# Attention scores issued by head pairs, with the job order, output shares and HGRN key-value products rearranged to match

A Trainium2 kernel in raw Bass, reviewed for correctness before it was run.

## The reference

~~~python
import jax, jax.numpy as jnp
from jax import lax
import numpy as np
D_MODEL = 1024
BATCH = 1
SEQ = 512
DEPTH = 1
D_MIX = D_MODEL
D_HGRN = D_MIX // 2
HGRN_HEAD_DIM = 128
HGRN_HEADS = D_HGRN // HGRN_HEAD_DIM
HGRN_CHUNK = 64
D_ATTN = D_MIX - D_HGRN
ATTN_HEAD_DIM = 64
ATTN_HEADS = D_ATTN // ATTN_HEAD_DIM
DILATED_PATTERNS = ((128, 1), (512, 4), (2048, 16))
D_IN_PROJ = 4 * D_HGRN + 3 * D_ATTN
N_EXPERTS = 32
TOP_K = 4
D_EXPERT = D_MODEL
SWIGLU_ALPHA = 1.702
SWIGLU_LIMIT = 7.0
MOE_BLOCK = 128
NORM_EPS = 1e-6
kernel_name = 'hymba_hgrn2_dilated_moe_block'
def _rmsnorm(x, g):
    xf = x.astype(jnp.float32)
    r = lax.rsqrt(jnp.mean(xf * xf, axis=-1, keepdims=True) + NORM_EPS)
    return (xf * r).astype(x.dtype) * g
def _head_rmsnorm(o, g, n_heads):
    B, S, W = o.shape
    of = o.astype(jnp.float32).reshape(B, S, n_heads, W // n_heads)
    of = of * lax.rsqrt(jnp.mean(of * of, axis=-1, keepdims=True) + NORM_EPS)
    return of.reshape(B, S, W).astype(o.dtype) * g
def _hgrn2(q, f_logit, v, lb):
    B, S, H, K = q.shape
    C = HGRN_CHUNK
    NC = S // C
    f = lb + (1.0 - lb) * jax.nn.sigmoid(f_logit)
    log_f = jnp.log(f)
    k = 1.0 - f
    def to_chunks(t):
        return t.reshape(B, NC, C, H, t.shape[-1]).transpose(1, 0, 3, 2, 4)
    causal = jnp.tril(jnp.ones((C, C), dtype=bool))
    def step(state, inp):
        qc, kc, vc, gc = inp
        b = jnp.cumsum(gc, axis=2)
        o_inter = jnp.einsum('bhtk,bhkv->bhtv', qc * jnp.exp(b), state)
        diff = b[:, :, :, None, :] - b[:, :, None, :, :]
        decay = jnp.exp(jnp.where(causal[:, :, None], diff, -jnp.inf))
        scores = jnp.einsum('bhtk,bhsk,bhtsk->bhts', qc, kc, decay)
        o_intra = jnp.einsum('bhts,bhsv->bhtv', scores, vc)
        b_last = b[:, :, -1:, :]
        new_state = (jnp.exp(b_last[:, :, 0, :])[..., None] * state
                     + jnp.einsum('bhsk,bhsv->bhkv', kc * jnp.exp(b_last - b), vc))
        return new_state, o_inter + o_intra
    V = v.shape[-1]
    s0 = jnp.zeros((B, H, K, V), jnp.float32)
    _, o = lax.scan(step, s0, (to_chunks(q), to_chunks(k), to_chunks(v), to_chunks(log_f)))
    return o.transpose(1, 0, 3, 2, 4).reshape(B, S, H * V)
def _dilated_pattern(q, k, v, window, dil):
    B, S, H, Dh = q.shape
    blk = window // dil
    span = dil * blk
    L = -(-S // span) * span
    M = L // dil
    nb = M // blk
    def to_classes(t):
        t = jnp.pad(t, ((0, 0), (0, L - S), (0, 0), (0, 0)))
        return t.reshape(B, M, dil, H, Dh).transpose(0, 2, 1, 3, 4).reshape(B, dil, nb, blk, H, Dh)
    def with_prev(t):
        prev = jnp.pad(t, ((0, 0), (0, 0), (1, 0), (0, 0), (0, 0), (0, 0)))[:, :, :-1]
        return jnp.concatenate([prev, t], axis=3)
    qc = to_classes(q)
    kw = with_prev(to_classes(k))
    vw = with_prev(to_classes(v))
    s = jnp.einsum('brnqhd,brnkhd->brnhqk', qc, kw) * (Dh ** -0.5)
    qi = jnp.arange(blk)[:, None]
    ki = jnp.arange(2 * blk)[None, :]
    dist = qi + blk - ki
    band = (dist >= 0) & (dist <= blk)
    has_prev = (jnp.arange(nb) > 0)[:, None, None] | (ki >= blk)[None]
    mask = band[None] & has_prev
    s = jnp.where(mask[None, None, :, None], s, -jnp.inf)
    m = jnp.max(s, axis=-1, keepdims=True)
    p = jnp.exp(s - m)
    den = jnp.sum(p, axis=-1)
    den_q = jnp.transpose(den, (0, 1, 2, 4, 3))
    o = jnp.einsum('brnhqk,brnkhd->brnqhd', p, vw) / den_q[..., None]
    lse = jnp.transpose(m[..., 0], (0, 1, 2, 4, 3)) + jnp.log(den_q)
    def from_classes(t):
        t = t.reshape((B, dil, M) + t.shape[4:])
        t = jnp.moveaxis(t, 1, 2)
        return t.reshape((B, L) + t.shape[3:])[:, :S]
    return from_classes(o), from_classes(lse)
def _dilated_mixture(q, k, v):
    outs = []
    lses = []
    for window, dil in DILATED_PATTERNS:
        o_p, lse_p = _dilated_pattern(q, k, v, window, dil)
        outs.append(o_p)
        lses.append(lse_p)
    wts = jax.nn.softmax(jnp.stack(lses, axis=0), axis=0)
    return jnp.sum(jnp.stack(outs, axis=0) * wts[..., None], axis=0)
def _clamped_swiglu(u):
    glu = jnp.minimum(u[..., ::2], SWIGLU_LIMIT)
    lin = jnp.clip(u[..., 1::2], -SWIGLU_LIMIT, SWIGLU_LIMIT)
    return glu * jax.nn.sigmoid(SWIGLU_ALPHA * glu) * (lin + 1.0)
def _moe(h, router_w, router_b, w_up, b_up, w_down, b_down):
    N, D = h.shape
    NK = N * TOP_K
    logits = (h @ router_w + router_b).astype(jnp.float32)
    top_vals, top_idx = lax.top_k(logits, TOP_K)
    gates = jax.nn.softmax(top_vals, axis=-1)
    flat_e = top_idx.reshape(-1)
    flat_tok = jnp.arange(NK, dtype=jnp.int32) // TOP_K
    order = jnp.argsort(flat_e)
    sorted_e = flat_e[order]
    sorted_tok = flat_tok[order]
    counts = jnp.bincount(flat_e, length=N_EXPERTS)
    padded = (counts + MOE_BLOCK - 1) // MOE_BLOCK * MOE_BLOCK
    pad_end = jnp.cumsum(padded)
    pad_start = pad_end - padded
    start = jnp.cumsum(counts) - counts
    dest = pad_start[sorted_e] + jnp.arange(NK, dtype=jnp.int32) - start[sorted_e]
    R = NK + N_EXPERTS * MOE_BLOCK
    NB = R // MOE_BLOCK
    xbuf = jnp.zeros((R, D), h.dtype).at[dest].set(h[sorted_tok])
    block_e = jnp.clip(jnp.searchsorted(pad_end, jnp.arange(NB) * MOE_BLOCK, side='right'),
                       0, N_EXPERTS - 1)
    def expert_block(args):
        xb, e = args
        u = xb @ w_up[e] + b_up[e]
        return _clamped_swiglu(u) @ w_down[e] + b_down[e]
    ybuf = lax.map(expert_block, (xbuf.reshape(NB, MOE_BLOCK, D), block_e)).reshape(R, D)
    y = ybuf[dest] * gates.reshape(-1)[order][:, None].astype(ybuf.dtype)
    return jnp.zeros((N, D), h.dtype).at[sorted_tok].add(y)
def setup_inputs(seed: int = 0) -> dict:
    key = jax.random.key(seed)
    ks = jax.random.split(key, 16)
    f32 = jnp.float32
    nrm = lambda k, shape, scale: jax.random.normal(k, shape, f32) * scale
    return {
        'x': jax.random.normal(ks[0], (BATCH, SEQ, D_MODEL), f32),
        'norm1_g': 1.0 + nrm(ks[1], (DEPTH, D_MODEL), 0.02),
        'w_in': nrm(ks[2], (DEPTH, D_MODEL, D_IN_PROJ), D_MODEL ** -0.5),
        'hgrn_lb_logits': nrm(ks[3], (DEPTH + 1, D_HGRN), 0.5),
        'hgrn_norm_g': 1.0 + nrm(ks[4], (DEPTH, D_HGRN), 0.02),
        'attn_norm_g': 1.0 + nrm(ks[5], (DEPTH, D_ATTN), 0.02),
        'w_out': nrm(ks[6], (DEPTH, D_MIX, D_MODEL), D_MIX ** -0.5),
        'norm2_g': 1.0 + nrm(ks[7], (DEPTH, D_MODEL), 0.02),
        'router_w': nrm(ks[8], (DEPTH, D_MODEL, N_EXPERTS), D_MODEL ** -0.5),
        'router_b': nrm(ks[9], (DEPTH, N_EXPERTS), 0.01),
        'w_up': nrm(ks[10], (DEPTH, N_EXPERTS, D_MODEL, 2 * D_EXPERT), D_MODEL ** -0.5),
        'b_up': nrm(ks[11], (DEPTH, N_EXPERTS, 2 * D_EXPERT), 0.01),
        'w_down': nrm(ks[12], (DEPTH, N_EXPERTS, D_EXPERT, D_MODEL), D_EXPERT ** -0.5),
        'b_down': nrm(ks[13], (DEPTH, N_EXPERTS, D_MODEL), 0.01),
        'final_norm_g': 1.0 + nrm(ks[14], (D_MODEL,), 0.02),
    }
def reference(x, norm1_g, w_in, hgrn_lb_logits, hgrn_norm_g, attn_norm_g, w_out, norm2_g,
              router_w, router_b, w_up, b_up, w_down, b_down, final_norm_g):
    B, S, D = x.shape
    f32 = jnp.float32
    lb_all = jnp.cumsum(jax.nn.softmax(hgrn_lb_logits.astype(f32), axis=0), axis=0)
    splits = [D_HGRN, 2 * D_HGRN, 3 * D_HGRN, 4 * D_HGRN, 4 * D_HGRN + D_ATTN, 4 * D_HGRN + 2 * D_ATTN]
    for l in range(DEPTH):
        h = _rmsnorm(x, norm1_g[l])
        proj = h @ w_in[l]
        hq, hf, hi, hg, aq, ak, av = jnp.split(proj, splits, axis=-1)
        lb = lb_all[l].reshape(HGRN_HEADS, HGRN_HEAD_DIM)
        to_h = lambda t: t.astype(f32).reshape(B, S, HGRN_HEADS, HGRN_HEAD_DIM)
        o_a = _hgrn2(to_h(hq), to_h(hf), to_h(hi), lb).astype(x.dtype)
        o_a = _head_rmsnorm(o_a, hgrn_norm_g[l], HGRN_HEADS) * jax.nn.silu(hg)
        to_a = lambda t: t.astype(f32).reshape(B, S, ATTN_HEADS, ATTN_HEAD_DIM)
        o_b = _dilated_mixture(to_a(aq), to_a(ak), to_a(av)).reshape(B, S, D_ATTN).astype(x.dtype)
        o_b = _head_rmsnorm(o_b, attn_norm_g[l], ATTN_HEADS)
        x = x + jnp.concatenate([o_a, o_b], axis=-1) @ w_out[l]
        h2 = _rmsnorm(x, norm2_g[l]).reshape(B * S, D)
        x = x + _moe(h2, router_w[l], router_b[l], w_up[l], b_up[l], w_down[l], b_down[l]).reshape(B, S, D)
    return _rmsnorm(x, final_norm_g)
_drawn_inputs = setup_inputs
def setup_inputs(seed=0):
    import zlib
    import numpy as np
    out = dict(_drawn_inputs(seed))
    spreads = {}
    factors = {'hgrn_norm_g': 3.163, 'b_up': 8.0, 'b_down': 8.0, 'final_norm_g': 2.872}
    for name, (base, spread) in spreads.items():
        noise = np.random.default_rng([zlib.crc32(name.encode()), seed]).standard_normal(out[name].shape)
        drawn = base * np.exp(spread * noise) if base else spread * noise
        out[name] = __import__('jax').numpy.asarray(drawn.astype(out[name].dtype))
    for name, factor in factors.items():
        out[name] = (out[name] * factor).astype(out[name].dtype)
    return out
~~~

## The kernel before

This version passed the check below.

Parts that the change does not touch are left out, as marked.

~~~python
import math
from contextlib import ExitStack
import numpy as np
import concourse.bass as bass
from concourse import mybir
F32 = mybir.dt.float32
F32R = mybir.dt.float32r
I32 = mybir.dt.int32
ALU = mybir.AluOpType
ACT = mybir.ActivationFunctionType
AX = mybir.AxisListType
P = 128
SEQ = 512
TT = SEQ // P
D = 1024
DK = D // P
HALF = D // 2
HH = 4
AH = 8
DH = HALF // AH
CH = 32
NCH = SEQ // CH
NE = 32
TOPK = 4
NF = 2 * D
EPS = 1e-6
ALPHA = 1.702
LIMIT = 7.0
SILU_LIMIT = ALPHA * LIMIT / (1.0 + math.exp(-ALPHA * LIMIT))
PATTERNS = ((128, 1), (512, 4), (2048, 16))
MAXX = 16
NEG = -1e30
RAW = 12
SPL = 6
UPC = DK
DNC = DK // 2
NC = UPC + DNC
PH = P // 2
PAIRS = (NE - 4) // 2
SMALLS = (NE - 2) // 2
def shape_constants():
# ... lines 42 to 49 left out
    for delta in range(TT - 1, -1, -1):
# ... lines 51 to 54 left out
        blocks.append(np.where(count > 0, np.log(np.maximum(count, 1)) * DH ** 0.5, NEG))
    cols["pairs"] = np.concatenate(blocks, 1)
    cols["chunk_causal"] = ((p // CH == f // CH) & (p <= f)) * 1.0
    cols["chunk_go"] = np.broadcast_to((np.arange(SEQ) % CH != 0)[None, :], (P, SEQ)) * 1.0
    cols["tile_go"] = np.broadcast_to((np.arange(TT * NE) % NE != 0)[None, :], (P, TT * NE)) * 1.0
    cols["free"] = np.concatenate([p >= 2, np.where(p < 2, p, 0)], 1) * 1.0
# ... lines 61 to 69 left out
def hybrid_moe_block(nc, x, norm1_g, w_in, lb_logits, hgrn_g, attn_g, w_out, norm2_g, router_w,
# ... lines 71 to 75 left out
    normed_dram = nc.dram_tensor("normed_rows", (SEQ + P, D), F32, kind="Internal").ap()
    acc_dram = nc.dram_tensor("residual_rows", (SEQ + P, D), F32, kind="Internal").ap()
    ctx = ExitStack()
    with ctx:
        sems = {}
        def S(name):
            if name not in sems:
                sems[name] = ctx.enter_context(nc.semaphore(name))
# ... lines 84 to 90 left out
        CW = max(b for _, b in where.values())
        C = at("shape_consts", [P, CW])
# ... lines 93 to 104 left out
        CNT = at("counts_i", [P, 2 * MAXX + 8], I32)
# ... lines 106 to 109 left out
        X = at("x_rows", [P, TT, D])
        ht0 = top[0]
        HT = at("h_T", [P, DK, SEQ])
# ... lines 113 to 115 left out
        F = at("f_T", [P, HH, SEQ])
        K = at("k_T", [P, HH, SEQ])
        Q = at("q_T", [P, HH, SEQ])
        g0 = top[0]
        G = at("gate_T", [P, HH, SEQ])
        v0 = top[0]
        V = at("v_rows", [P, TT, HALF])
        AQ = at("aq_T", [P, 4, SEQ])
        AK = at("ak_T", [P, 4, SEQ])
        AV = at("av_rows", [P, TT, HALF])
        oa0 = top[0]
        OA = at("attn_rows", [P, TT, HALF])
        rw_sb = at("router_w_sb", [P, DK, NE])
        hg0 = top[0]
        QE = at("q_mid", [P, 2, SEQ])
        KE = at("k_mid", [P, 2, SEQ])
        QB = at("q_start", [P, 2, SEQ])
        KD = at("k_end", [P, 2, SEQ])
        B = at("log_decay", [P, SEQ])
        DD = at("decay_to_mid", [P, SEQ])
        DE = at("decay_to_end", [P, SEQ])
        KDT = at("k_end_rows", [P, 2, TT, P])
        A = at("intra_T", [P, 2, TT, P])
        ST = at("states", [P, NCH, P])
        R = at("o_norm", [P, SEQ])
        RM = at("o_mean", [P, SEQ])
        RN = at("o_newton", [P, SEQ])
        SQ = at("o_sq", [P, SEQ])
        vec_rows = at("vec_rows", [24, P])
        HX = over("h_high", [P, DK, SEQ], ht0, F32R)
        HL = over("h_low", [P, DK, SEQ], shared, F32R)
        WPH = over("w_in_high", [P, 4, DK, P], wb0, F32R)
        WPL = over("w_in_low", [P, 4, DK, P], wb0 + 16384, F32R)
        WPR = over("w_in_raw", [P, 2, DK, P], oa0)
        XN = over("x_scaled", [P, TT, D], fk0)
        junk = over("x_sq", [P, D], g0)
        ZR = over("zero_rows", [P, D], hg0)
        E = over("scores", [P, 2, 1280], fk0)
        PTs = over("probs_T", [P, 2, 1280], fk0 + 10240)
        osq = over("attn_sq", [P, TT, DH], fk0 + 20480)
        assert fk0 + 20480 + 1024 <= g0
        H2T = HT[:, 0:HH, :].rearrange("p k s -> p (k s)").rearrange("p (b k m) -> p b k m", b=2, m=P)
# ... lines 158 to 160 left out
        LG = over("router_work", [P, 8, TT * NE], oa0)
        assert v0 + 20480 + 12288 <= oa0 and oa0 + 8192 <= hg0
        top[0] = hg0
        end = top[0] + 46 * 1024 + 512
        assert end <= nc.sbuf_usable_end, (end, nc.sbuf_usable_end)
        slot_at = [(hg0 if n < 6 else fk0 - 6 * 8192 if n < 9 else fk0 - RAW * 8192) + n * 8192 for n in range(RAW)]
        raw = [over(f"w_raw{n}", [P, NF], slot_at[n]) for n in range(RAW)]
        wl = [over(f"w_low{n}", [P, NF], slot_at[n], F32R) for n in range(RAW)]
# ... lines 169 to 172 left out
        XG = at("gathered", [P, D])
# ... lines 174 to 176 left out
        GL = at("glu", [P, D])
        LN = at("lin", [P, D])
        SG = at("sig", [P, D])
# ... lines 180 to 183 left out
        Y = at("y_rows", [P, D])
        BSU = at("bias_sel_up", [64, P], F32R)
        BSD = at("bias_sel_down", [64, P], F32R)
        BSU2 = at("bias_sel_up_half", [64, P], F32R)
        BSD2 = at("bias_sel_down_half", [64, P], F32R)
        ID = at("expert_ids", [P, NE + 1], I32)
        ES = at("bias_row_at", [64, NE + 1])
        small_row = at("small_row", [P, NE])
        IDXG = at("gather_rows", [P, 1], I32)
        IDXS = at("scatter_rows", [P, 1], I32)
        assert top[0] <= fk0 - 3 * 8192
        SEL = over("slot_sel", [P, TT, P], y0)
        FU = over("up_fold", [P, NF], gl0 + 4096, F32R)
        FY = over("down_fold", [P, D], y0, F32R)
        FM = over("fold", [P, P], fm0, F32R)
# ... lines 199 to 201 left out
        TA = over("turn_sel", [P, TOPK, TT, P], gl0 + 4096)
        TB = over("turn_vals", [P, TOPK, TT, NE, 2], gl0)
        TW = over("turn_work", [P, TOPK, TT, NE], al0)
        TP = over("turn_pos_work", [P, TOPK, TT, NE], al0 + 2048)
        XF = over("final_rows", [P, TT, D], shared)
        GF = over("final_g_rows", [P, D], shared + 16384)
        YF = over("final_out", [P, TT, D], shared + 16384 + 4096)
        PS = ctx.enter_context(nc.psum_tensor("psum", [P, 8, 512], F32))
# ... lines 210 to 217 left out
        ssa, ra = small[:, 96:128], small[:, 128:160]
        dec = small[:, 160:192]
        rtmp = small[:, 192:224]
        top8 = small[:, 224:256].rearrange("p (t n) -> p t n", n=8)
        rt = small[:, 256:264].rearrange("p (a t) -> p a t", t=TT)
        itf = small[:, 264:280]
        warm = small[:, 280:283]
        key_col, rank, is_small, place = (small[0:NE, 112 + n:113 + n] for n in range(4))
        key_row, diag, perm = LG[:, 6, 0:NE], LG[:, 6, NE:2 * NE], LG[:, 6, 2 * NE:3 * NE + 1]
        twice = LG[:, 1, 0:2 * NE]
        turn_pos = small[:, 96:112]
        counts = small[:, 288:320]
        jobs = [("vec",)] + [("hT", k) for k in range(DK)]
        for g in ("f", "q", "v"):
            jobs += [(g, j) for j in range(4)]
        BETWEEN = ("g", "aq", "ak", "av")
        for h in range(HH):
            g = BETWEEN[h]
            kv = [("kv", h, j) for j in range(4)]
            jobs += [("kdT", h), ("sc", h)] + ([(g, 0)] + kv if g != "av" else kv + [(g, 0)])
            jobs += [(g, 1), ("o", h), (g, 2), ("ss", h), (g, 3)]
        jobs += [("qk", 0, i) for i in range(TT)]
        for h in range(AH):
            if h + 1 < AH:
                jobs += [("qk", h + 1, i) for i in range(TT)]
            jobs += [("xa", n) for n in ([h - 1] if 1 <= h < AH - 1 else [])]
            jobs += [("pt", h, c) for c in range(3)] + [("pv", h)]
        LATE_SHARES = (2 * TT - 2, 2 * TT - 1)
        jobs += [("xa", n) for n in LATE_SHARES]
        jobs += [("oT", j) for j in range(4)]
        for i in range(TT + 2):
            jobs += [("x2", i, n) for n in range(2) if i < TT]
            jobs += [("h2T", i - 1, n) for n in range(2) if 1 <= i <= TT]
            jobs += [("lg", i - 2) for _ in range(1) if i >= 2]
        jobs += [("pos",)]
        number = {name: n for n, name in enumerate(jobs)}
        uses = [len([n for n in range(len(jobs)) if n % 8 == b]) for b in range(8)]
        bank_full = [S(f"bank_full{b}") for b in range(8)]
        bank_free = [S(f"bank_free{b}") for b in range(8)]
        def bank(*name):
            return PS[:, number[name] % 8, :]
        def full(eng, *name):
            n = number[name]
            eng.wait_ge(bank_full[n % 8], n // 8 + 1)
        def freed(eng, *name):
            n = number[name]
            eng.wait_ge(bank_free[n % 8], n // 8 + 1)
        def free_sem(*name):
            return bank_free[number[name] % 8]
        def full_sem(*name):
            return bank_full[number[name] % 8]
        GROUPS = {"f": 1, "g": 3, "q": 0, "v": 2, "aq": 4, "ak": 5, "av": 6}
        GORDER = ["f", "q", "v", "g", "aq", "ak", "av"]
        def used(eng, c):
            g = GORDER[c // 4]
            full(eng, g, 3 if g in ("v", "av") else c % 4)
        KB = {0: 0, 1: 512, 3: 896, 2: 1024}
        EOFF = [128 * i * (i + 1) // 2 for i in range(TT)]
        U = PS[:, 0:4, :]
        Yp = PS[:, 4:6, :]
        T = PS[:, 6:8, :].rearrange("p b (k m) -> p (b k) m", m=P)
# ... lines 279 to 292 left out
        class Chunks:
# ... lines 294 to 301 left out
            def starts(self, n):
                return self.off + n if self.mul == 0 else NC + n
        CHUNKS = [("up", c) for c in range(UPC)] + [("down", c) for c in range(DNC)]
        FIRST = Chunks(0, 0, 0)
        SECOND = Chunks(0, 0, UPC)
        END = Chunks(0, 0, UPC + NC * (NE - 1))
        THIRD = Chunks(0, 0, UPC + NC)
        LAST = Chunks(0, 0, UPC + NC * (NE - 2))
# ... lines 310 to 320 left out
        LAST_A = use_x(NE)
        OVER = LAST_A + 1
        block = ctx.enter_context(nc.Block())
        @block.sync
        def _(sp):
# ... lines 326 to 347 left out
            for n in range(2):
                sp.dma_start(Wb[:, n, :, :], w_out[:, n * 512:(n + 1) * 512].rearrange("(k p) n -> p k n", p=P)
                             ).then_inc(S(f"w_out{n}"), 16)
            sp.dma_start(X[:, :, :], xv).then_inc(S("x_again"), 16)
            def load(q, n, m, e):
                kind, c = CHUNKS[n]
                if q.starts(m) >= RAW:
                    sp.wait_ge(chunk_used, q.count(m, 1 - RAW))
                if kind == "up":
                    src = w_up[bass.ds(e, 1), c * P:(c + 1) * P, :].rearrange("e p n -> p (e n)")
                    dst = raw[q.slot(m, RAW)][:, :]
                else:
                    src = w_down[bass.ds(e, 1), 2 * c * P:2 * (c + 1) * P, :].rearrange("e (p t) n -> p (e t n)", t=2)
                    dst = raw[q.slot(m, RAW)][:, :]
                sp.dma_start(dst, src).then_inc(raw_landed[q.slot(m, RAW)], 16)
            def step(q, e_up, e_down, first=0):
                for n in range(first, NC):
                    e = e_up if n < UPC else e_down
                    if e is not None:
                        load(q, n, n if e_up is not None else n - UPC, e)
            freed(sp, "o", HH - 1)
            for n in range(6):
                load(FIRST, n, n, 0)
            sp.wait_ge(S("attn_read"), AH)
            sp.dma_start(G2[:, :], norm2_g.to_broadcast([P, D])).then_inc(S("g2_in"), 16)
            sp.dma_start(bias_raw[0:NE, 0:NF], b_up).then_inc(S("bias_in"), 16)
# ... lines 374 to 473 left out
        def hgrn_exps(act, h):
# ... lines 475 to 483 left out
            act.activation(QB[:, b, :], B[:, :], ACT.Exp).then_inc(S("exps"), 1)
            act.activation(dec[:, NCH * b:NCH * (b + 1)], B[:, CH - 1::CH], ACT.Exp).then_inc(S("exps"), 1)
        @block.scalar
        def _(act):
# ... lines 488 to 723 left out
        def _(dve):
# ... lines 725 to 781 left out
            def chunked(ap):
                return ap.rearrange("p (c s) -> p c s", s=CH)
            def decays(h):
                if h == 0:
                    dve.wait_ge(S("log_f"), HH)
                else:
                    dve.wait_ge(S("exps"), 5 * h)
                link(dve.tensor_tensor_scan(B[:, :], cst("chunk_go"), F[:, h, :], 0.0, ALU.mult, ALU.add))
                bc = chunked(B[:, :])
                mid = bc[:, :, CH // 2 - 1:CH // 2].broadcast_to([P, NCH, CH])
                end = bc[:, :, CH - 1:CH].broadcast_to([P, NCH, CH])
                dve.tensor_tensor(chunked(DE[:, :]), end, bc, ALU.subtract).then_inc(S("decays"), 1)
                dve.tensor_tensor(chunked(DD[:, :]), bc, mid, ALU.subtract).then_inc(S("decays"), 1)
# ... lines 795 to 807 left out
            for h in range(HH):
# ... lines 809 to 817 left out
                for j in range(4):
                    full(dve, "kv", h, j)
                if h:
                    full(dve, "o", h - 1)
                for c in range(1, NCH):
                    kv = bank("kv", h, (c - 1) % 4)[:, (c - 1) // 4 * P:(c - 1) // 4 * P + P]
                    if c == 1:
                        ins = dve.tensor_copy(ST[:, 1, :], kv)
                    else:
                        ins = dve.scalar_tensor_tensor(ST[:, c, :], ST[:, c - 1, :],
                                                       dec[:, NCH * b + c - 1:NCH * b + c], kv, ALU.mult, ALU.add)
                    if c >= NCH - 4:
                        last = {NCH - 4: 3, NCH - 3: 0, NCH - 2: 1, NCH - 1: 2}[c]
                        ins.then_inc(free_sem("kv", h, last), 1)
                        if c < NCH - 1:
                            freed(dve, "kv", h, last)
                    else:
                        link(ins)
                if h + 1 < HH:
# ... lines 837 to 852 left out
                if h == 0:
                    gate(3)
                else:
                    freed(dve, "g", h)
                if h + 1 < HH:
                    w_low(19 + 4 * h)
            def masked_max(h):
                for i in range(TT):
                    full(dve, "qk", h, i)
                    n = TT * (h % 2) + i
                    if h >= 2:
                        full(dve, "pt", h - 2, 2)
                    dve.tensor_tensor_reduce(E[:, h % 2, EOFF[i]:EOFF[i] + P * (i + 1)], bank("qk", h, i)[:, 0:P * (i + 1)],
                                             cst("pairs")[:, (TT - 1 - i) * P:], 1.0, -3e38, ALU.add, ALU.max,
                                             mx[:, n:n + 1]).then_inc(free_sem("qk", h, i), 1)
                    freed(dve, "qk", h, i)
                    dve.tensor_scalar(nmx[:, n:n + 1], mx[:, n:n + 1], -DH ** -0.5, None, ALU.mult
                                      ).then_inc(S("neg_max"), 1)
            def add_share(*name):
                i, n = (name[1] // 2, name[1] % 2) if name[0] == "xa" else name[1:]
                full(dve, *name)
                dve.tensor_tensor(X[:, i, n * 512:(n + 1) * 512], X[:, i, n * 512:(n + 1) * 512], bank(*name), ALU.add
                                  ).then_inc(free_sem(*name), 1)
            masked_max(0)
            for h in range(AH):
                if h + 1 < AH:
                    masked_max(h + 1)
                if 1 <= h < AH - 1:
                    if h == 1:
                        dve.wait_ge(S("x_again"), 16)
                    add_share("xa", h - 1)
                full(dve, "pt", h, 1)
                if h >= 2:
                    full(dve, "pv", h - 2)
                dve.tensor_copy(PTs[:, h % 2, 512:1024], bank("pt", h, 1)).then_inc(free_sem("pt", h, 1), 1)
                dve.wait_ge(S("probs"), TT * (h + 1))
                b = TT * (h % 2)
                link(dve.reciprocal(rden[:, b:b + TT], den[:, b:b + TT]))
                full(dve, "pv", h)
                dve.tensor_tensor(OA[:, :, h * DH:(h + 1) * DH], bank("pv", h)[:, 0:TT * DH].rearrange("p (t d) -> p t d", d=DH),
                                  spread(rden[:, b:b + TT], DH), ALU.mult).then_inc(free_sem("pv", h), 1)
                freed(dve, "pv", h)
                oh = OA[:, :, h * DH:(h + 1) * DH]
                link(dve.tensor_tensor(osq[:, :, :], oh, oh, ALU.mult))
                link(dve.tensor_reduce(ssa[:, TT * h:TT * (h + 1)], osq[:, :, :], AX.X, ALU.add))
            mean_eps(ssa, ssa, DH)
            link(refined(ra, ssa, rtmp[:, 0:AH * TT]))
            for h in range(AH):
                oh = OA[:, :, h * DH:(h + 1) * DH]
                dve.tensor_tensor(oh, oh, spread(ra[:, TT * h:TT * (h + 1)], DH), ALU.mult).then_inc(S("attn_read"), 1)
            dve.wait_ge(S("bias_in"), 64)
            dve.tensor_copy(bias_hl[:, :], bias_raw[:, :]).then_inc(S("bias_high"), 1)
            dve.wait_ge(S("bias_high"), 1)
            link(dve.tensor_tensor(bias_hl[NE:2 * NE, :], bias_raw[NE:2 * NE, :], bias_hl[NE:2 * NE, :].bitcast(F32), ALU.subtract))
            for n in LATE_SHARES:
                add_share("xa", n)
            dve.wait_ge(S("g2_in"), 16)
            for i in range(TT + 2):
                if i < TT:
                    for n in range(2):
                        freed(dve, "xa", 2 * i + n)
                        add_share("x2", i, n)
                    dve.wait_ge(S("ss2"), i + 1)
                    r, mean = r2[:, i:i + 1], ss2[:, i:i + 1]
                    mean_eps(mean, mean, D)
                    link(refined(r, mean, rtmp[:, 0:1]))
                    dve.scalar_tensor_tensor(H2[:, i, :], X[:, i, :], r, G2[:, :], ALU.mult, ALU.mult
# ... lines 920 to 926 left out
                if i >= 2:
                    full(dve, "lg", i - 2)
                    tile = slice((i - 2) * NE, (i - 1) * NE)
                    dve.tensor_copy(LG[:, 0, tile], bank("lg", i - 2)[:, 0:NE]).then_inc(free_sem("lg", i - 2), 1)
                    freed(dve, "lg", i - 2)
# ... lines 932 to 1017 left out
            def make_sel(col, offset=None):
                for i in range(TT):
                    p_col = pos_t[:, i, bass.ds(col, 1)]
                    if offset is None:
                        ins = dve.tensor_scalar(SEL[:, i, :], cst("iota"), p_col, None, ALU.is_equal)
                    else:
                        ins = dve.tensor_scalar(SEL[:, i, :], cst("iota"), p_col, offset, ALU.subtract, ALU.is_equal)
                    ins.then_inc(sel_ready, 1)
# ... lines 1026 to 1160 left out
        def _(pe):
            def begin(*name):
                n = number[name]
                if n >= 8:
                    pe.wait_ge(bank_free[n % 8], n // 8)
                return bank(*name)
            def blocks_of(o):
                return o.rearrange("p (t m) -> p t m", m=P)
            def blocks(*name):
                return blocks_of(begin(*name))
            pe.wait_ge(S("c_in"), 16)
            pe.wait_ge(S("vec_in"), 64)
            pe.transpose(begin("vec")[:, 0:24], vec_rows[:, :], ident[0:24, 0:24]).then_inc(full_sem("vec"), 1)
            for k in range(DK):
                o = blocks("hT", k)
                for i in range(TT):
                    if i < TT // 2:
                        pe.wait_ge(S("xn"), i + 1)
                    else:
                        pe.wait_ge(S("xn_rest"), i + 1 - TT // 2)
                    ins = pe.transpose(o[:, i, :], XN[:, i, k * P:(k + 1) * P], ident)
                ins.then_inc(full_sem("hT", k), 1)
            def project(g, j):
                c = 4 * GORDER.index(g) + j
                rows = g in ("v", "av")
                pe.wait_ge(S("w_in_low"), c - j + 4 if rows else c + 1)
                o = begin(g, j)
                for k in range(DK):
                    if c == 0:
                        freed(pe, "hT", k)
                    for h_part, w_part in ((HL, WPH), (HX, WPH), (HX, WPL)):
                        if rows:
                            ins = pe.matmul(blocks_of(o), h_part[:, k, j * P:(j + 1) * P], w_part[:, :, k, :],
                                            start=(k == 0 and h_part is HL), stop=(k == DK - 1 and w_part is WPL))
                        else:
                            ins = pe.matmul(o, w_part[:, j, k, :], h_part[:, k, :],
                                            start=(k == 0 and h_part is HL), stop=(k == DK - 1 and w_part is WPL))
                ins.then_inc(full_sem(g, j), 1)
            for g in ("f", "q", "v"):
                for j in range(4):
                    project(g, j)
            def hgrn_inputs(h):
                b = h % 2
                pe.wait_ge(S("qk_scaled"), 4 * (h + 1))
                o = blocks("kdT", h)
                for i in range(TT):
                    ins = pe.transpose(o[:, i, :], KD[:, b, i * P:(i + 1) * P], ident)
                ins.then_inc(full_sem("kdT", h), 1)
                o = blocks("sc", h)
                for i in range(TT):
                    s = slice(i * P, (i + 1) * P)
                    ins = pe.matmul(o[:, i, :], KE[:, b, s], QE[:, b, s], start=True, stop=True)
                ins.then_inc(full_sem("sc", h), 1)
                if BETWEEN[h] != "av":
                    project(BETWEEN[h], 0)
                freed(pe, "kdT", h)
                if h == 0:
                    for j in range(4):
                        freed(pe, "v", j)
                for j in range(4):
                    o = blocks("kv", h, j)
                    r = slice(j * CH, (j + 1) * CH)
                    for i in range(TT):
                        ins = pe.matmul(o[:, i, :], KDT[r, b, i, :], V[r, i, h * P:(h + 1) * P], start=True, stop=True)
                    ins.then_inc(full_sem("kv", h, j), 1)
                if BETWEEN[h] == "av":
                    project(BETWEEN[h], 0)
                project(BETWEEN[h], 1)
            def hgrn_outputs(h):
                b = h % 2
                o = begin("o", h)
                freed(pe, "sc", h)
                freed(pe, "kv", h, 2)
                for i in range(TT):
                    s = slice(i * P, (i + 1) * P)
                    ins = pe.matmul(o[:, s], V[:, i, h * P:(h + 1) * P], A[:, b, i, :], start=(i == 0), stop=False,
                                    skip_group_check=True)
                for c in range(1, NCH):
                    s = slice(c * CH, (c + 1) * CH)
                    ins = pe.matmul(o[:, s], ST[:, c, :], QB[:, b, s], start=False, stop=(c == NCH - 1),
                                    skip_group_check=True)
                ins.then_inc(full_sem("o", h), 1)
                project(BETWEEN[h], 2)
                o = begin("ss", h)
                pe.wait_ge(S("o_sq"), h + 1)
                pe.matmul(o, ones, SQ[:, :], start=True, stop=True).then_inc(full_sem("ss", h), 1)
                project(BETWEEN[h], 3)
            for h in range(HH):
                hgrn_inputs(h)
                hgrn_outputs(h)
            def attn_scores(h):
                if h == 0:
                    for j in range(4):
                        freed(pe, "aq", j)
                        freed(pe, "ak", j)
                        freed(pe, "av", j)
                r = slice(DH * (h % 2), DH * (h % 2) + DH)
                for i in range(TT):
                    ins = pe.matmul(begin("qk", h, i)[:, 0:(i + 1) * P], AQ[r, h // 2, i * P:(i + 1) * P],
                                    AK[r, h // 2, 0:(i + 1) * P], start=True, stop=True)
                    ins.then_inc(full_sem("qk", h, i), 1)
            def hgrn_share(n):
                if n == 0:
                    for h in range(HH):
                        freed(pe, "o", h)
                    pe.wait_ge(S("w_out0"), 16)
                    pe.wait_ge(S("w_out1"), 16)
                i = n // 2
                o = begin("xa", n)
                for k in range(HH):
                    ins = pe.matmul(o, G[:, k, i * P:(i + 1) * P], Wb[:, n % 2, k, :], start=(k == 0), stop=(k == HH - 1))
                ins.then_inc(full_sem("xa", n), 1)
            attn_scores(0)
            for h in range(AH):
                if h + 1 < AH:
                    attn_scores(h + 1)
                if 1 <= h < AH - 1:
                    hgrn_share(h - 1)
                pe.wait_ge(S("probs"), TT * (h + 1))
                for c, tiles in enumerate(((0,), (1, 3), (2,))):
                    o = begin("pt", h, c)
                    for kt in tiles:
                        for i in range(kt, TT):
                            a = KB[kt] - KB[tiles[0]] + (i - kt) * P
                            e0 = EOFF[i] + kt * P
                            ins = pe.transpose(o[:, a:a + P], E[:, h % 2, e0:e0 + P], ident)
                    ins.then_inc(full_sem("pt", h, c), 1)
                o = begin("pv", h)
                for c in range(3):
                    freed(pe, "pt", h, c)
                for i in range(TT):
                    for kt in range(i + 1):
                        a = KB[kt] + (i - kt) * P
                        ins = pe.matmul(o[:, i * DH:(i + 1) * DH], PTs[:, h % 2, a:a + P], AV[:, kt, h * DH:(h + 1) * DH],
                                        start=(kt == 0), stop=(kt == i))
                ins.then_inc(full_sem("pv", h), 1)
            for n in LATE_SHARES:
                hgrn_share(n)
            pe.wait_ge(S("attn_read"), AH)
            for j in range(4):
                o = blocks("oT", j)
                for i in range(TT):
                    ins = pe.transpose(o[:, i, :], OA[:, i, j * P:(j + 1) * P], ident)
                ins.then_inc(full_sem("oT", j), 1)
            for j in range(4):
                freed(pe, "oT", j)
            pe.wait_ge(S("rw_in"), 16)
            pe.wait_ge(S("rb_in"), 16)
            for i in range(TT + 2):
                for n in range(2):
                    if i < TT:
                        o = begin("x2", i, n)
                        for k in range(HH, DK):
                            ins = pe.matmul(o, HT[:, k, i * P:(i + 1) * P], Wb[:, n, k, :], start=(k == HH), stop=(k == DK - 1))
                        ins.then_inc(full_sem("x2", i, n), 1)
                for n in range(2):
                    if 1 <= i <= TT:
                        pe.wait_ge(S("h2_rows"), i)
                        o = blocks("h2T", i - 1, n)
                        for k in range(4):
                            c = (4 * n + k) * P
                            ins = pe.transpose(o[:, k, :], H2[:, i - 1, c:c + P], ident)
                        ins.then_inc(full_sem("h2T", i - 1, n), 1)
                if i >= 2:
                    o = begin("lg", i - 2)[:, 0:NE]
                    for n in range(2):
                        freed(pe, "h2T", i - 2, n)
                    for k in range(DK):
                        pe.matmul(o, H2T[:, (i - 2) % 2, k, :], rw_sb[:, k, :], start=(k == 0), stop=False)
                    ins = pe.matmul(o, ones[0:1, :], rb_row[0:1, :], start=False, stop=True)
                    ins.then_inc(full_sem("lg", i - 2), 1)
            pe.wait_ge(S("selected"), 1)
            o = begin("pos")
            sel = LG[:, 2, :].rearrange("p (t e) -> p t e", e=NE)
            counts_of = o[:, 0:(TT + 1) * NE].rearrange("p (t e) -> p t e", e=NE)
            pe.matmul(o[:, 0:(TT + 1) * NE], cst("before"), LG[:, 2:4, :].rearrange("p n e -> p (n e)")[:, 0:(TT + 1) * NE],
                      start=True, stop=False, skip_group_check=True)
            for t in range(TT):
                ins = pe.matmul(counts_of[:, t + 1:, :], ones, sel[:, t:t + 1, :].broadcast_to([P, TT - t, NE]), start=False,
                                stop=(t == TT - 1), skip_group_check=True)
            ins.then_inc(full_sem("pos"), 1)
            def select(n, use, col):
                pe.wait_ge(sel_ready, n * TT + TT)
# ... lines 1344 to 1356 left out
            def order():
                pe.wait_ge(order_ready, 1)
                pe.matmul(Yflat[:, 0:NE], cst("tok")[0:NE, 0:1].broadcast_to([NE, P]), perm[0:NE, 0:NE], start=True, stop=True)
                pe.matmul(Yflat[0:64, 64:64 + NE + 1], twice[0:NE, :], perm[0:NE, :], start=True, stop=True)
                pe.matmul(Yflat[:, 128:128 + NE], ones[0:NE, :], diag[0:NE, :], start=True, stop=True).then_inc(S("order_full"), 1)
            def x_transposed(g, use, rows=P):
                pe.wait_ge(gathered, (g + 1) * 16)
# ... lines 1364 to 1378 left out
            def products(o, passes, width, first=False, last=False):
                for n, (x_part, w_part) in enumerate(passes):
                    for j in range(width // 512):
                        ins = pe.matmul(o[:, j, :], x_part, w_part[:, j * 512:(j + 1) * 512], start=(first and n == 0),
                                        stop=(last and n == len(passes) - 1))
                return ins
            def passes(high, low, w_high, w_low):
# ... lines 1386 to 1388 left out
            def up(p, sel=None):
# ... lines 1390 to 1393 left out
                for j in range(4):
                    pe.matmul(U[:, j, :], (BSU if sel is None else sel)[:, :], bias_hl[:, j * 512:(j + 1) * 512], start=True, stop=False)
            def up_chunk(q, c):
                pe.wait_ge(wl_ready, q.count(c, 1))
# ... lines 1398 to 1403 left out
            def up_fold(fold):
                pe.wait_ge(u_half, fold + 1)
                for j in range(4):
                    ins = pe.matmul(U[:, j, :], FM[PH:P, :], FU[PH:P, j * 512:(j + 1) * 512], start=False, stop=True, skip_group_check=True)
                ins.then_inc(u_folded, 1)
            def down(p, a_use):
# ... lines 1410 to 1412 left out
            def down_chunk(q, m, c):
                pe.wait_ge(wl_ready, q.count(m, 1))
                s = q.slot(m, SPL)
                for t in range(2):
                    k, w = 2 * c + t, slice(t * D, (t + 1) * D)
                    ins = products(Yp, passes(ah[:, k, :], al[:, k, :], wh[:, s, w], wl[q.slot(m, RAW)][:, w]), D, first=(k == 0))
                ins.then_inc(chunk_used, 1)
            def down_bias(p):
                pe.wait_ge(bsd_ready, p + 1)
                for j in range(2):
                    ins = pe.matmul(Yp[:, j, :], BSD[:, :], bias_hl[:, NF + j * 512:NF + (j + 1) * 512], start=False, stop=True)
                ins.then_inc(y_full, 1)
            def down_bias_half(p):
                pe.wait_ge(bsd_ready, p + 1)
                for j in range(2):
                    pe.matmul(Yp[:, j, :], BSD2[:, :], bias_hl[:, NF + j * 512:NF + (j + 1) * 512], start=True, stop=False)
            def down_chunk_half(q, m, c):
                pe.wait_ge(wl_ready, q.count(m, 1))
                s = q.slot(m, SPL)
                for t in range(2):
                    k, w = 2 * c + t, slice(t * D, (t + 1) * D)
                    ins = products(Yp, half_passes(ah[:, k, :], wh[:, s, w], wl[q.slot(m, RAW)][:, w]), D, last=(k == DK - 1))
                ins.then_inc(chunk_used, 1)
            def down_fold(fold):
                pe.wait_ge(y_half, fold + 1)
                for j in range(2):
                    ins = pe.matmul(Yp[:, j, :], FM[PH:P, :], FY[PH:P, j * 512:(j + 1) * 512], start=False, stop=True, skip_group_check=True)
                ins.then_inc(y_full, 1)
            def big_step(p, q, half_before, more=True):
                up(p)
                for c in range(UPC):
                    up_chunk(q, c)
                    if c == 1:
                        a_transposed(p - 1, use_a(p - 1), PH if half_before else P)
                down(p - 1, use_a(p - 1))
                if half_before:
                    down_bias_half(p - 1)
                for c in range(DNC):
                    if half_before:
                        down_chunk_half(q, UPC + c, c)
                    else:
                        down_chunk(q, UPC + c, c)
                    if c == 0 and more:
                        x_transposed(p + 1, use_x(p + 1), PH)
                if not half_before:
# ... lines 1458 to 1516 left out
def kernel(**inputs):
# ... lines 1518 to 1525 left out
    args = [nc.dram_tensor(name, a.shape, mybir.dt.from_np(a.dtype), kind="ExternalInput").ap() for name, a in arrays.items()]
    out = nc.dram_tensor("out", (1, SEQ, D), F32, kind="ExternalOutput").ap()
# ... lines 1528 to 1531 left out
~~~

## The change

The change lets TensorE work on different row groups back to back. The 64-row score matmuls of heads h and h+1 alternate, and the four 32-row HGRN key-value products alternate over their four banks. The PSUM job list is reordered so that two heads' scores fill all eight banks at once. The output-projection shares and the masked maxima move to after each head's `pv`, so that VectorE frees banks in the order TensorE needs them.

~~~diff
--- before.py
+++ after.py
@@ -235,14 +235,18 @@
             g = BETWEEN[h]
             kv = [("kv", h, j) for j in range(4)]
             jobs += [("kdT", h), ("sc", h)] + ([(g, 0)] + kv if g != "av" else kv + [(g, 0)])
             jobs += [(g, 1), ("o", h), (g, 2), ("ss", h), (g, 3)]
-        jobs += [("qk", 0, i) for i in range(TT)]
+        def pair_scores(h):
+            return [("qk", g, i) for g in (h, h + 1) for i in range(TT)]
+        jobs += pair_scores(0)
+        SHARES = {1: 0, 2: 1, 3: 2, 4: 3, 5: 4, 6: 5}
         for h in range(AH):
-            if h + 1 < AH:
-                jobs += [("qk", h + 1, i) for i in range(TT)]
-            jobs += [("xa", n) for n in ([h - 1] if 1 <= h < AH - 1 else [])]
             jobs += [("pt", h, c) for c in range(3)] + [("pv", h)]
+            if h in SHARES:
+                jobs += [("xa", SHARES[h])]
+            if h % 2 == 0 and h + 2 < AH:
+                jobs += pair_scores(h + 2)
         LATE_SHARES = (2 * TT - 2, 2 * TT - 1)
         jobs += [("xa", n) for n in LATE_SHARES]
         jobs += [("oT", j) for j in range(4)]
         for i in range(TT + 2):
@@ -873,15 +877,10 @@
                 full(dve, *name)
                 dve.tensor_tensor(X[:, i, n * 512:(n + 1) * 512], X[:, i, n * 512:(n + 1) * 512], bank(*name), ALU.add
                                   ).then_inc(free_sem(*name), 1)
             masked_max(0)
+            masked_max(1)
             for h in range(AH):
-                if h + 1 < AH:
-                    masked_max(h + 1)
-                if 1 <= h < AH - 1:
-                    if h == 1:
-                        dve.wait_ge(S("x_again"), 16)
-                    add_share("xa", h - 1)
                 full(dve, "pt", h, 1)
                 if h >= 2:
                     full(dve, "pv", h - 2)
                 dve.tensor_copy(PTs[:, h % 2, 512:1024], bank("pt", h, 1)).then_inc(free_sem("pt", h, 1), 1)
@@ -894,8 +893,16 @@
                 freed(dve, "pv", h)
                 oh = OA[:, :, h * DH:(h + 1) * DH]
                 link(dve.tensor_tensor(osq[:, :, :], oh, oh, ALU.mult))
                 link(dve.tensor_reduce(ssa[:, TT * h:TT * (h + 1)], osq[:, :, :], AX.X, ALU.add))
+                if h % 2 == 1 and h + 2 < AH:
+                    masked_max(h + 2)
+                if h in SHARES:
+                    if SHARES[h] == 0:
+                        dve.wait_ge(S("x_again"), 16)
+                    add_share("xa", SHARES[h])
+                if h % 2 == 0 and h + 2 < AH:
+                    masked_max(h + 2)
             mean_eps(ssa, ssa, DH)
             link(refined(ra, ssa, rtmp[:, 0:AH * TT]))
             for h in range(AH):
                 oh = OA[:, :, h * DH:(h + 1) * DH]
@@ -1216,14 +1223,15 @@
                 freed(pe, "kdT", h)
                 if h == 0:
                     for j in range(4):
                         freed(pe, "v", j)
-                for j in range(4):
-                    o = blocks("kv", h, j)
-                    r = slice(j * CH, (j + 1) * CH)
-                    for i in range(TT):
-                        ins = pe.matmul(o[:, i, :], KDT[r, b, i, :], V[r, i, h * P:(h + 1) * P], start=True, stop=True)
-                    ins.then_inc(full_sem("kv", h, j), 1)
+                kv = [blocks("kv", h, j) for j in range(4)]
+                for i in range(TT):
+                    for j in range(4):
+                        r = slice(j * CH, (j + 1) * CH)
+                        ins = pe.matmul(kv[j][:, i, :], KDT[r, b, i, :], V[r, i, h * P:(h + 1) * P], start=True, stop=True)
+                        if i == TT - 1:
+                            ins.then_inc(full_sem("kv", h, j), 1)
                 if BETWEEN[h] == "av":
                     project(BETWEEN[h], 0)
                 project(BETWEEN[h], 1)
             def hgrn_outputs(h):
@@ -1253,13 +1261,13 @@
                     for j in range(4):
                         freed(pe, "aq", j)
                         freed(pe, "ak", j)
                         freed(pe, "av", j)
-                r = slice(DH * (h % 2), DH * (h % 2) + DH)
                 for i in range(TT):
-                    ins = pe.matmul(begin("qk", h, i)[:, 0:(i + 1) * P], AQ[r, h // 2, i * P:(i + 1) * P],
-                                    AK[r, h // 2, 0:(i + 1) * P], start=True, stop=True)
-                    ins.then_inc(full_sem("qk", h, i), 1)
+                    for g in (h, h + 1):
+                        r = slice(DH * (g % 2), DH * (g % 2) + DH)
+                        pe.matmul(begin("qk", g, i)[:, 0:(i + 1) * P], AQ[r, h // 2, i * P:(i + 1) * P],
+                                  AK[r, h // 2, 0:(i + 1) * P], start=True, stop=True).then_inc(full_sem("qk", g, i), 1)
             def hgrn_share(n):
                 if n == 0:
                     for h in range(HH):
                         freed(pe, "o", h)
@@ -1271,12 +1279,8 @@
                     ins = pe.matmul(o, G[:, k, i * P:(i + 1) * P], Wb[:, n % 2, k, :], start=(k == 0), stop=(k == HH - 1))
                 ins.then_inc(full_sem("xa", n), 1)
             attn_scores(0)
             for h in range(AH):
-                if h + 1 < AH:
-                    attn_scores(h + 1)
-                if 1 <= h < AH - 1:
-                    hgrn_share(h - 1)
                 pe.wait_ge(S("probs"), TT * (h + 1))
                 for c, tiles in enumerate(((0,), (1, 3), (2,))):
                     o = begin("pt", h, c)
                     for kt in tiles:
@@ -1293,8 +1297,12 @@
                         a = KB[kt] + (i - kt) * P
                         ins = pe.matmul(o[:, i * DH:(i + 1) * DH], PTs[:, h % 2, a:a + P], AV[:, kt, h * DH:(h + 1) * DH],
                                         start=(kt == 0), stop=(kt == i))
                 ins.then_inc(full_sem("pv", h), 1)
+                if h in SHARES:
+                    hgrn_share(SHARES[h])
+                if h % 2 == 0 and h + 2 < AH:
+                    attn_scores(h + 2)
             for n in LATE_SHARES:
                 hgrn_share(n)
             pe.wait_ge(S("attn_read"), AH)
             for j in range(4):
~~~

## The check

The check is the build for the chip, then a run in the instruction-level simulator with its race detector on. The run must end, and the outputs must be finite and agree with the reference within bounds. The ways it can end:

A. it passes
B. a data race: two accesses to the same memory (SBUF, PSUM or DRAM) that nothing orders, a PSUM bank conflict among them
C. a semaphore race: a wait that different increments can meet, or an increment or clear that is not ordered with a wait and can change what the wait sees
D. deadlock or hang: instructions wait on each other for ever, whether the build finds the cycle, the simulator stops, or the run times out
E. NaN or inf turns up in an output or on the way
F. wrong values: finite, but they differ from the reference by more than the check allows
G. a read of memory that was never written or still holds another tile's data, or an access out of bounds
H. the build refuses the kernel: no space, an operand or instruction that the hardware rules do not allow, or a check of the builder such as low-precision accumulation
I. the chip stops the program with an error

## The review, before the run

**Job numbers and banks.** `vec`, `hT`, the first projections and HGRN fill jobs 0–68 as before. The attention part still has 72 jobs, 69–140, so `oT` still starts at 141 and later banks do not move. The new order is:
- qk0/qk1 69–76; pt0 77–79, pv0 80; qk2/qk3 81–88
- pt1 89–91, pv1 92, xa0 93; pt2 94–96, pv2 97, xa1 98; qk4/qk5 99–106
- pt3 107–109, pv3 110, xa2 111; pt4 112–114, pv4 115, xa3 116; qk6/qk7 117–124
- pt5 125–127, pv5 128, xa4 129; pt6 130–132, pv6 133, xa5 134; pt7 135–137, pv7 138; xa6, xa7 139, 140

**Issue order against job order.** `attn_scores` issues 69, 73, 70, 74, and so on. The eight jobs of a pair lie in eight different banks, so each bank is still filled in job order. `full` and `freed` therefore keep their meaning of n//8+1.

**Deadlock, head by head.** `begin(n)` needs job n-8 freed.
- qk2/qk3 need qk1 freed by `masked_max(1)`, plus pt0 and pv0. All precede `masked_max(2)` on VectorE.
- pt1 and pv1 (89–92) need qk2, freed by `masked_max(2)` at the end of VectorE's trip 0.
- xa0 (93) needs qk(3,0). VectorE runs `masked_max(3)` before `add_share` on odd trips, so this closes.
- qk(5,3) (106) needs xa1 (98). On even trips the share is added before `masked_max(4)`, so this closes too.
- 111→103, 124→116, 129→121 and 137→129 follow the same pattern.

**ScalarE (hidden).** If it exponentiates head h+1 before copying pt(h), it needs `masked_max(h+1)`. That runs at the end of VectorE trip h-1 and needs only pt(h-1) copied. The opposite order works as well. `neg_max` still counts heads 0 to 7 in order.

**Start of attention.** Job 73 waits for `o` of head 3 (65) and job 75 for `ss` of head 3 (67), now before qk0 has finished. This would hang if the engine freeing those jobs first needed any job of qk0 that TensorE issues behind them. VectorE's HGRN loop precedes `masked_max(0)`. `attn_scores(0)` already waits for every `av`. ScalarE's lines are hidden, so this spot deserves the least trust.

**Reused buffers.**
- `E[:, h % 2]`, `mx`, `nmx`: `masked_max(h)` waits `full(dve, "pt", h - 2, 2)`. That fill follows TensorE's wait on `probs`, so the exponentials and transposes of head h-2 are done.
- `den`: head h+2's exponential needs `neg_max` from a `masked_max` that now follows the linked reciprocal of head h.
- `PTs`: still guarded by `full(dve, "pv", h - 2)` on VectorE.
- `X`: `x_again` is waited before share 0, the first add. Shares 0–5 plus `LATE_SHARES` cover all eight once each.
- `G` and `Wb`: share 0 still waits for all `o` jobs and both `w_out` loads.

**Key-value products.** All four `blocks("kv", h, j)` waits come first. They concern banks of earlier jobs. VectorE already waited for all four kv jobs before using any, so no new cycle arises there. Each bank gets its increment on its own i = TT-1 matmul. Every product is a closed start/stop group. The start flag clears written-bits, not earlier results, so alternating banks loses nothing.

**Row tiles and PSUM.** The PSUM page of the Trainium skill warns about different row tiles writing one bank together. Here the four 32-row slices of a head write four different banks, and the two 64-row slices of a pair write different banks; when a later job reuses a bank, `begin` first waits for its `bank_free`.

**Shapes and coverage.** `attn_scores` runs for 0, 2, 4, 6, where h // 2 equals (h+1) // 2, so both heads read the right `AQ`/`AK` slab. `masked_max` runs once for each head 0–7. Operands and arithmetic are unchanged, so the numerics are too.

A 90%, B 2%, C 1%, D 4%, E 0.5%, F 1%, G 0.5%, H 0.8%, I 0.2%.
Forecast: A

## The result

The version passed the check.

## An earlier try

An earlier version of this change deadlocked:

~~~text
DeadlockException: Deadlock detected!
simulate(): machine quiescent with 6 timeline(s) still parked — deadlock:
  core 0 I-1525: parked on SemWait { wait: SyncWait { sync_type: semaphore, id: 100, ant_name: Some("bank_full0"), wait_mode: sem_ge_imm, wait_value: Some(15), wait_reg: None }, receive_overhead_ns: 4 }
  core 0 I-242: parked on SemWait { wait: SyncWait { sync_type: semaphore, id: 172, ant_name: Some("attn_read"), wait_mode: sem_ge_imm, wait_value: Some(8), wait_reg: None }, receive_overhead_ns: 0 }
  core 0 I-2761: parked on SemWait { wait: SyncWait { sync_type: semaphore, id: 106, ant_name: Some("bank_full6"), wait_mode: sem_ge_imm, wait_value: Some(14), wait_reg: None }, receive_overhead_ns: 7 }
  core 0 I-2763: parked on DeviceAcquire { device: Engine { engine: DVE, component: WAIT_STAGE }, role: OTHER, parts: DeviceParts { mask: 65535, mode: 0 } }
  core 0 I-4851: parked on SemWait { wait: SyncWait { sync_type: semaphore, id: 114, ant_name: Some("bank_free6"), wait_mode: sem_ge_imm, wait_value: Some(13), wait_reg: None }, receive_overhead_ns: 12 }
[cut]
~~~

From that version to this one:

~~~diff
--- before.py
+++ after.py
@@ -236,22 +236,22 @@
             kv = [("kv", h, j) for j in range(4)]
             jobs += [("kdT", h), ("sc", h)] + ([(g, 0)] + kv if g != "av" else kv + [(g, 0)])
             jobs += [(g, 1), ("o", h), (g, 2), ("ss", h), (g, 3)]
         def pair_scores(h):
             return [("qk", g, i) for g in (h, h + 1) for i in range(TT)]
         jobs += pair_scores(0)
         SHARES = {1: 0, 2: 1, 3: 2, 4: 3, 5: 4, 6: 5}
         for h in range(AH):
             jobs += [("pt", h, c) for c in range(3)] + [("pv", h)]
+            if h in SHARES:
+                jobs += [("xa", SHARES[h])]
             if h % 2 == 0 and h + 2 < AH:
                 jobs += pair_scores(h + 2)
-            if h in SHARES:
-                jobs += [("xa", SHARES[h])]
         LATE_SHARES = (2 * TT - 2, 2 * TT - 1)
         jobs += [("xa", n) for n in LATE_SHARES]
         jobs += [("oT", j) for j in range(4)]
         for i in range(TT + 2):
             jobs += [("x2", i, n) for n in range(2) if i < TT]
             jobs += [("h2T", i - 1, n) for n in range(2) if 1 <= i <= TT]
             jobs += [("lg", i - 2) for _ in range(1) if i >= 2]
         jobs += [("pos",)]
         number = {name: n for n, name in enumerate(jobs)}
@@ -884,28 +884,30 @@
                 if h >= 2:
                     full(dve, "pv", h - 2)
                 dve.tensor_copy(PTs[:, h % 2, 512:1024], bank("pt", h, 1)).then_inc(free_sem("pt", h, 1), 1)
                 dve.wait_ge(S("probs"), TT * (h + 1))
                 b = TT * (h % 2)
                 link(dve.reciprocal(rden[:, b:b + TT], den[:, b:b + TT]))
                 full(dve, "pv", h)
                 dve.tensor_tensor(OA[:, :, h * DH:(h + 1) * DH], bank("pv", h)[:, 0:TT * DH].rearrange("p (t d) -> p t d", d=DH),
                                   spread(rden[:, b:b + TT], DH), ALU.mult).then_inc(free_sem("pv", h), 1)
-                if h + 2 < AH:
-                    masked_max(h + 2)
                 freed(dve, "pv", h)
                 oh = OA[:, :, h * DH:(h + 1) * DH]
                 link(dve.tensor_tensor(osq[:, :, :], oh, oh, ALU.mult))
                 link(dve.tensor_reduce(ssa[:, TT * h:TT * (h + 1)], osq[:, :, :], AX.X, ALU.add))
+                if h % 2 == 1 and h + 2 < AH:
+                    masked_max(h + 2)
                 if h in SHARES:
                     if SHARES[h] == 0:
                         dve.wait_ge(S("x_again"), 16)
                     add_share("xa", SHARES[h])
+                if h % 2 == 0 and h + 2 < AH:
+                    masked_max(h + 2)
             mean_eps(ssa, ssa, DH)
             link(refined(ra, ssa, rtmp[:, 0:AH * TT]))
             for h in range(AH):
                 oh = OA[:, :, h * DH:(h + 1) * DH]
                 dve.tensor_tensor(oh, oh, spread(ra[:, TT * h:TT * (h + 1)], DH), ALU.mult).then_inc(S("attn_read"), 1)
             dve.wait_ge(S("bias_in"), 64)
             dve.tensor_copy(bias_hl[:, :], bias_raw[:, :]).then_inc(S("bias_high"), 1)
             dve.wait_ge(S("bias_high"), 1)
             link(dve.tensor_tensor(bias_hl[NE:2 * NE, :], bias_raw[NE:2 * NE, :], bias_hl[NE:2 * NE, :].bitcast(F32), ALU.subtract))
@@ -1290,22 +1292,22 @@
                 o = begin("pv", h)
                 for c in range(3):
                     freed(pe, "pt", h, c)
                 for i in range(TT):
                     for kt in range(i + 1):
                         a = KB[kt] + (i - kt) * P
                         ins = pe.matmul(o[:, i * DH:(i + 1) * DH], PTs[:, h % 2, a:a + P], AV[:, kt, h * DH:(h + 1) * DH],
                                         start=(kt == 0), stop=(kt == i))
                 ins.then_inc(full_sem("pv", h), 1)
+                if h in SHARES:
+                    hgrn_share(SHARES[h])
                 if h % 2 == 0 and h + 2 < AH:
                     attn_scores(h + 2)
-                if h in SHARES:
-                    hgrn_share(SHARES[h])
             for n in LATE_SHARES:
                 hgrn_share(n)
             pe.wait_ge(S("attn_read"), AH)
             for j in range(4):
                 o = blocks("oT", j)
                 for i in range(TT):
                     ins = pe.transpose(o[:, i, :], OA[:, i, j * P:(j + 1) * P], ident)
                 ins.then_inc(full_sem("oT", j), 1)
             for j in range(4):
~~~

## Which parts matter

Each of these was run through the same check:

- the change without its part at lines 877 to 883 (from `for h in range(AH):`) of the kernel before: failed with a data race ("PsumBankConflict: PSUM bank conflict (core 0): DVE READ(psum) and the earlier PE WRITE(psum) both use PSUM bank 1, partitions 0-31, and nothing orders them: the earlier instruction is PE instruction #921 and engine DVE is only synchronized with PE instructions through #916. Two engines may not access one 2048-byte PSUM bank within the same 32-partition quadrant at the same time, reads included and whether or not their bytes overlap (here partitions 0-127 on PE and 0-127 on DVE): the bank is one single-ported RAM per partition and the hardware does not ar")
- the change without its part at lines 1220 to 1225 (from `for j in range(4):`) of the kernel before: passed the check
- the change without its part at lines 1257 to 1261 (from `r = slice(DH * (h % 2), DH * (h % 2) + DH)`) of the kernel before: deadlocked ("DeadlockException: Deadlock detected! / simulate(): machine quiescent with 30 timeline(s) still parked — deadlock: /   core 0 I-1477: parked on DeviceAcquire { device: Engine { engine: Activation, component: WAIT_STAGE }, role: OTHER, parts: DeviceParts { mask: 65535, mode: 0 } }")

## Why

**What an earlier try decided.** Deadlock was the main risk, and the earlier version shows how narrow the margin was. It placed xa1 after the qk4/qk5 pair in the job list. The numbers then ran pt2 94–96, pv2 97, qk4 98–101, qk5 102–105, xa1 106, pt3 107–109, pv3 110.

The message fits that count. `bank_free6` awaited at 13 is `begin` of job 110, which needs job 102, qk(5,0). `bank_full6` awaited at 14 is `full(dve, "pv", h)` for job 110. In VectorE's trip 3, that wait stands before `masked_max(h + 2)`, which would run `masked_max(5)` and free qk(5,0). In TensorE's trip 3, `begin("pv", h)` stands before the pv fill. So VectorE waits for a fill that TensorE will not start until VectorE frees a bank further down its own program. The `attn_read` wait follows from this.

**Why this version closes.** With `jobs += [("xa", SHARES[h])]` ahead of `pair_scores(h + 2)`, xa1 is 98, qk4 is 99–102 and qk5 is 103–106. pv3 is still 110, but job 102 is now qk(4,3). `masked_max(4)` frees it at the end of trip 2, before trip 3 waits for pv3. In the same way pv1 (92) needs qk(2,3) (84), and pv5 (128) needs qk(6,3) (120).

qk(5,0) is now 103, and the next job in its bank is xa2 (111). VectorE reaches xa2 after `if h % 2 == 1 and h + 2 < AH:` has run `masked_max(5)`. With the share first on odd trips, VectorE would wait for a share whose bank only the later maximum frees. That variant was not run.

TensorE also follows the job list here: `hgrn_share` stands before `attn_scores(h + 2)`. With those two swapped under this job list, qk(5,3) (106) would wait for xa1 (98), not yet issued, and TensorE would block itself. That was not run either.

**One maximum per head.** Leaving out the part at lines 877 to 883 keeps the old maxima at the loop top beside the new ones at its end. Head 2 is then reduced at the end of trip 0 and again at the start of trip 1. The second `full(dve, "qk", h, i)` passes on an old count, while bank 1 (job 81) may already hold pt(1,0) (job 89).

The reported bank is 1. The gap from #916 to #921 also fits: qk(2,3), then qk(3,3), then four transposes, if TensorE's waits are not numbered. That last match is a reading of the numbers, not a tool statement.

**Both heads must be issued.** Leaving out the new `attn_scores` body, while it is called only for heads 0, 2, 4 and 6, means no instruction fills any qk bank of an odd head. `masked_max(1)` then waits for `bank_full1` to reach 10, but job 73, which should raise it, is never issued, and TensorE cannot get past head 0, whose pt(0,1) VectorE has yet to copy. The run deadlocked. The printed part of its message names only a ScalarE instruction.

**Key-value products.** Without their regrouping the kernel also passed. Each of the four products has its own bank, and each bank is signalled on its own last matmul. Neither order carries the correctness of the other parts.

**Buffer reuse.** `E`, `mx` and `nmx` of head h+2 are guarded by `full(dve, "pt", h - 2, 2)` inside `masked_max`. `den` is read by the reciprocal before `masked_max(h + 2)` gives ScalarE its `neg_max`. The race detector raised nothing.

**Not settled.** ScalarE's order is left out above. No run tells whether the VectorE order on even trips matters. By count it does not: `masked_max(4)` waits only up to qk(4,3), which TensorE issues before the qk(5,3) that needs xa1 freed. No timing is shown.

## On a chip

The PSUM page of the Trainium skill says that two TensorE writes from different row tiles of one tiling mode into one bank and quadrant collide, or at one or two columns silently give wrong sums. By the code the alternating row slices write different banks, so this form keeps clear of that collision, but no chip run is shown. Whether the alternation really overlaps in the array, and so whether it is faster, is also not shown.

## The review in hindsight

The forecast was right. The deciding step was numbering every attention job and asking, for a `begin(n)`, who frees job n-8 and where that stands in VectorE's program. Applied to every job, that method finds the earlier version's deadlock by count alone.

The list had a gap at the place that mattered most. Past the second pair of heads it names 98, 103, 116, 121 and 129 as holders, but never works out pv3: 110 needs 102. That is the pair that hung the earlier version, where 102 was qk(5,0). Here 102 is qk(4,3), so the conclusion stands, but it was not closed by a quoted line.

One argument is also credited with more than it does. For job 106 the review says the share is added before `masked_max(4)`, "so this closes too". The maximum waits for pt(2,2) (96) and jobs 99–102, all issued before 106, so the opposite VectorE order would close as well. What does matter there is TensorE issuing `hgrn_share` before `attn_scores(h + 2)`, which the review did not state.

Finding no new cycle in the key-value regrouping agrees with the pass; the run without it shows that the other parts do not need it.

## What to carry to other kernels

When jobs rotate through a fixed set of banks, moving one job in the list can change which older job a later one displaces. Recount every n against n minus the bank count, and check that the engine freeing the older job does so before it waits for the newer one. Here, by count, where a share stands against a pair of score jobs makes the difference between that deadlock and a pass; VectorE's and TensorE's orders were changed along with the list, and the changes were not run apart. When consumers move within a loop, also check that each runs exactly once: a repeated wait passes on an old count and guards nothing.
